# A change to a kernel

A Trainium2 kernel in Tile. Each change is traced through the code before it is run; then its result is given, and at the end why.

## The inputs

From the reference program:

~~~python
D_MODEL = 2048
BATCH = 1
SEQ = 256
DEPTH = 1
DEC_BATCH = 8
DEC_SEQ = 8
PAST_LEN = 1024
PAGE_SIZE = 128
A_HEADS = 8
A_DK = 128
A_DV = 128
A_WIDTH = A_HEADS * A_DV
A_CHUNK = 64
B_HEADS = 8
Q_RANK = 512
KV_RANK = 512
NOPE_DIM = 128
ROPE_DIM = 64
V_DIM = 128
B_WIDTH = B_HEADS * V_DIM
ROPE_THETA = 10000.0
MLA_SCALE = (NOPE_DIM + ROPE_DIM) ** -0.5
Q_BLOCK = 128
D_FF = 4 * D_MODEL
EPS = 1e-6
IN_SIZES = (A_HEADS * A_DK, A_HEADS * A_DK, A_HEADS * A_DV, A_WIDTH, Q_RANK, KV_RANK, ROPE_DIM, D_MODEL, D_MODEL)
IN_COLS = 3 * A_HEADS * A_DK + A_WIDTH + Q_RANK + KV_RANK + ROPE_DIM + 2 * D_MODEL
kernel_name = "hgrn2_mla_gated_hybrid_step"
~~~

The reference program's inputs, by name, type and shape:

~~~text
x_prompt: float32 [1, 256, 2048]
x_sample: float32 [8, 8, 2048]
c_prompt: float32 [1, 2048]
c_sample: float32 [8, 2048]
cache_ckv: float32 [1, 80, 128, 512]
cache_kpe: float32 [1, 80, 128, 64]
state_hgrn: float32 [1, 8, 8, 128, 128]
page_table: int32 [8, 8]
w_ada: float32 [1, 2048, 12288]
b_ada: float32 [1, 12288]
g_pre_mix: float32 [1, 2048]
g_post_mix: float32 [1, 2048]
g_pre_mlp: float32 [1, 2048]
g_post_mlp: float32 [1, 2048]
w_in: float32 [1, 2048, 9280]
lb_logits: float32 [2, 1024]
g_hgrn_norm: float32 [1, 1024]
w_a_out: float32 [1, 1024, 2048]
g_q_norm: float32 [1, 512]
w_q_up: float32 [1, 512, 1536]
g_kv_norm: float32 [1, 512]
w_kv_up: float32 [1, 512, 2048]
w_b_out: float32 [1, 1024, 2048]
w_o: float32 [1, 2048, 2048]
w_up: float32 [1, 2048, 8192]
w_down: float32 [1, 8192, 2048]
~~~

## The kernel

This version passes the check below. Parts that the changes do not touch are left out, as marked.

~~~python
from contextlib import ExitStack
import concourse.bass as bass
import concourse.tile as tile
from concourse import mybir
from concourse._compat import with_exitstack
F32 = mybir.dt.float32
F32R = mybir.dt.float32r
I32 = mybir.dt.int32
U8 = mybir.dt.uint8
AF = mybir.ActivationFunctionType
ALU = mybir.AluOpType
AX = mybir.AxisListType
PSUM = bass.MemoryType.PSUM
DRAM = bass.MemoryType.DRAM
D = 2048
NP = 256
NB = 8
NT = 8
NS = NB * NT
N = NP + NS
P = 128
KF = D // P
NH = 8
DK = 128
RANK = 512
RF = RANK // P
ROPE = 64
DFF = 4 * D
EPS = 1e-6
SCALE = (128 + ROPE) ** -0.5
PAST = 1024
LEVELS = (32, 16, 8, 4, 2, 1)
C_ONES, C_ROT, C_FOLD = 0, 128, 256
C_COS, C_SIN, C_SCAN, C_CAUS = 320, 640, 960, 1280
C_NEW, C_VM, C_PEXP, C_PR, C_E9, C_END = 1408, 1920, 1924, 2052, 2053, 2062
def _consts():
# ... lines 37 to 48 left out
    pos = np.concatenate([np.arange(NP), np.tile(PAST + np.arange(NT), NB)]).astype(np.float32)
    ang = (pos[None, :] * inv[:, None]).astype(np.float32).astype(np.float64)
    c[:, C_COS:C_COS + N] = np.tile(np.cos(ang), (4, 1))
    c[:, C_SIN:C_SIN + N] = np.tile(np.sin(ang), (4, 1))
# ... lines 53 to 72 left out
    return c, masks, np.eye(P, dtype=np.float32)
# ... lines 74 to 83 left out
):
    nc = tc.nc
    dbg = dbg or {}
    def dump(name, ap):
        if name in dbg:
            nc.sync.dma_start(out=dbg[name], in_=ap)
    w_ada, w_in, w_a_out, w_q_up = w_ada[0], w_in[0], w_a_out[0], w_q_up[0]
    w_kv_up, w_b_out, w_o, w_up, w_down = w_kv_up[0], w_b_out[0], w_o[0], w_up[0], w_down[0]
    const = ctx.enter_context(tc.tile_pool(name="const", bufs=1))
    wraw = ctx.enter_context(tc.tile_pool(name="wraw", bufs=3))
    whl = ctx.enter_context(tc.tile_pool(name="whl", bufs=3))
    adap = ctx.enter_context(tc.tile_pool(name="adap", bufs=1))
    acc = ctx.enter_context(tc.tile_pool(name="acc", bufs=4, space=PSUM))
    aux = ctx.enter_context(tc.tile_pool(name="aux", bufs=4, space=PSUM))
    dram = ctx.enter_context(tc.tile_pool(name="dram", bufs=1, space=DRAM))
    cst = const.tile([P, C_END], F32, name="cst")
    ident = const.tile([P, P], F32, name="ident")
    lmask = const.tile([P, len(LEVELS), P], U8, name="lmask")
# ... lines 102 to 106 left out
    def bank(pool=None):
        if pool is acc:
            return acc.tile([P, 512], F32, name="acc")
        return aux.tile([P, 512], F32, name="aux")
    def log_exp_tables(after):
        with tc.issue_after(after.ins):
            nc.scalar.preload_act_table_set("natural_log_exp_and_others")
    def mm(out, lhsT, rhs, start, stop):
        nc.tensor.matmul(out, lhsT=lhsT, rhs=rhs, start=start, stop=stop)
    def transpose(out, in_, k):
        nc.tensor.transpose(out=out, in_=in_, identity=ident[:k, :k])
    def mul(out, a, b, eng=None):
        (eng or nc.vector).tensor_tensor(out=out, in0=a, in1=b, op=ALU.mult)
    def add(out, a, b, eng=None):
        (eng or nc.vector).tensor_tensor(out=out, in0=a, in1=b, op=ALU.add)
    def sub(out, a, b, eng=None):
        (eng or nc.vector).tensor_tensor(out=out, in0=a, in1=b, op=ALU.subtract)
    def split(hi, lo, src):
        nc.scalar.copy(out=hi, in_=src)
        sub(lo, src, hi.bitcast(F32))
    def bc(ap, shape):
        return ap.broadcast_to(shape)
    def load_w(w2d, k0, nk, c0, ncols):
        raw = wraw.tile([P, 2048], F32, name="raw")
        rv = raw[:, 0:nk * ncols].rearrange("p (k c) -> p k c", c=ncols)
        nc.sync.dma_start(
            out=rv, in_=w2d[k0 * P:(k0 + nk) * P, c0:c0 + ncols].rearrange("(k p) c -> p k c", p=P))
        return raw, rv
    def split_w(rv, k0, nk, ncols):
        hi = whl.tile([P, 1024], F32R, name="whi")
        lo = whl.tile([P, 1024], F32R, name="wlo")
        hv = hi[:, 0:nk * ncols].rearrange("p (k c) -> p k c", c=ncols)
        lv = lo[:, 0:nk * ncols].rearrange("p (k c) -> p k c", c=ncols)
        split(hv, lv, rv[:, k0:k0 + nk])
        return hv, lv
    def mm3(out, wh, wl, xh, xl, start, stop):
        mm(out, wh, xh, start, False)
        mm(out, wh, xl, False, False)
        mm(out, wl, xh, False, stop)
    side = {"work": None, "per": 0}
    def advance(n):
        for _ in range(n):
            if side["work"] is not None and next(side["work"], 1) == 1:
                side["work"] = None
    def finish_side():
        while side["work"] is not None:
            advance(1)
    hook = {"every": 0, "n": 0}
    def tick():
        if hook["every"]:
            hook["n"] += 1
            if hook["n"] % hook["every"] == 0:
                next(ada_steps, None)
        advance(side["per"])
    def gemm(w2d, kt0, nkt, c0, xh, xl):
        ps = [bank(acc), bank(acc)]
        for r0 in range(0, nkt, 8):
            raw, rv = load_w(w2d, kt0 + r0, 8, c0, 256)
            for s in range(2):
                hv, lv = split_w(rv, 4 * s, 4, 256)
                for k in range(4):
                    kk = r0 + 4 * s + k
                    for m in range(2):
                        ms = slice(m * P, (m + 1) * P)
                        mm3(ps[m][:, 0:N], hv[:, k, ms], lv[:, k, ms], xh[:, kk], xl[:, kk],
                            kk == 0, kk == nkt - 1)
            tick()
        return ps
    def rstd_of(x, tmp, r):
        nc.scalar.activation(out=tmp, in_=x, func=AF.Ln)
        nc.scalar.activation(out=r, in_=tmp, func=AF.Exp, scale=-0.5)
        mul(tmp, r, r)
        mul(tmp, tmp, x)
        nc.vector.tensor_scalar(out=tmp, in0=tmp, scalar1=-0.5, scalar2=1.5, op0=ALU.mult, op1=ALU.add)
        mul(r, r, tmp)
    def mean_eps(out, ps, n):
        nc.vector.tensor_scalar(out=out, in0=ps, scalar1=1.0 / n, scalar2=EPS, op0=ALU.mult, op1=ALU.add)
    mod = const.tile([P, 96, 9], F32, name="mod")
    vec = const.tile([P, 192], F32, name="vec")
    lbv = const.tile([P, 3, 8], F32, name="lbv")
    cT = const.tile([P, KF, 32], F32, name="cT")
    pidx = const.tile([P, NB], I32, name="pidx")
    V_GPM, V_GPO, V_GPL, V_GPD, V_LB, V_GH, V_GQ, V_GKV, V_BA = 0, 16, 32, 48, 64, 80, 88, 92, 96
    def pool(name, bufs=1, side="left"):
        return tc.tile_pool(name=name, bufs=bufs, side=side, reuse_waits="tile")
    pstack = ExitStack()
    ppool = pstack.enter_context(pool("ppool", 1, "right"))
    part = ppool.tile([P, 4, 2, N], F32, name="part")
    init = ExitStack()
    ip = init.enter_context(tc.tile_pool(name="init", bufs=1, side="right", reuse_waits="tile"))
    ca = ip.tile([P, 2, P], F32, name="ca")
    nc.sync.dma_start(out=ca[:, 0], in_=c_sample.rearrange("b (f c) -> (b f) c", c=P))
    nc.sync.dma_start(out=ca[0:KF, 1], in_=c_prompt.rearrange("o (f c) -> (o f) c", c=P))
    nc.sync.dma_start(out=ident, in_=eye)
    sc_ = ip.tile([P, 2, P], F32, name="sc_")
    nc.vector.memset(cT, 0.0)
    ps = bank()
    for i, n in ((0, P), (1, KF)):
        nc.scalar.activation(out=sc_[0:n, i], in_=ca[0:n, i], func=AF.Sigmoid)
        mul(sc_[0:n, i], sc_[0:n, i], ca[0:n, i])
        transpose(ps[:, i * P:i * P + n], sc_[0:n, i], n)
    nc.vector.tensor_copy(out=cT[:, :, 0:1], in_=ps[:, P:P + KF].rearrange("p (f o) -> p f o", o=1))
    nc.vector.tensor_copy(out=cT[:, :, 1:9], in_=ps[:, 0:P].rearrange("p (b f) -> p f b", f=KF))
    def vcol(base, f):
        return vec[:, base + f:base + f + 1]
    def ada_gen():
        for cc in (4, 0, 5, 1, 6, 2, 7, 3) + tuple(range(8, 24)):
            ps = bank()
            for r0 in range(0, KF, 4):
                raw, rv = load_w(w_ada, r0, 4, cc * 512, 512)
                for k in range(4):
                    mm(ps[32 * k:32 * (k + 1)], cT[:, r0 + k], rv[:, k], r0 == 0, r0 == KF - 4)
                if r0 == KF - 4:
                    row = adap.tile([P, 512], F32, name="adarow")
                    nc.scalar.copy(out=row, in_=ps)
                    p2 = bank()
                    for j in range(4):
                        mm(p2[:, j * 9:(j + 1) * 9], row[:, j * P:(j + 1) * P], cst[:, C_E9:C_E9 + 9], True, True)
                    add(mod[:, 4 * cc:4 * cc + 4], p2[:, 0:36].rearrange("p (j c) -> p j c", c=9),
                        bc(vec[:, V_BA + 4 * cc:V_BA + 4 * cc + 4, None], [P, 4, 9]))
                yield
    ada_steps = ada_gen()
    for _ in range(3):
        next(ada_steps)
    nc.scalar.dma_start(out=cst, in_=consts)
    vrow = ip.tile([96, P], F32, name="vrow")
    brow = ip.tile([96, P], F32, name="brow")
    for src, r0, n in ((g_pre_mix, V_GPM, 16), (g_post_mix, V_GPO, 16), (g_pre_mlp, V_GPL, 16),
                       (g_post_mlp, V_GPD, 16), (lb_logits, V_LB, 16), (g_hgrn_norm, V_GH, 8),
                       (g_q_norm, V_GQ, 4), (g_kv_norm, V_GKV, 4)):
        nc.scalar.dma_start(out=vrow[r0:r0 + n], in_=src.rearrange("o (r c) -> (o r) c", c=P))
    nc.scalar.dma_start(out=brow, in_=b_ada.rearrange("o (r c) -> (o r) c", c=P))
    ptab = ip.tile([8, NB], I32, name="ptab")
    nc.scalar.dma_start(out=ptab, in_=page_table.rearrange("b g -> g b"))
    ps = bank()
    transpose(ps[:, 0:96], vrow, 96)
    transpose(ps[:, 96:192], brow, 96)
    nc.scalar.copy(out=vec, in_=ps[:, 0:192])
    def late_init():
        mraw = ip.tile([P, len(LEVELS), P], F32, name="mraw")
        nc.scalar.dma_start(out=mraw, in_=masks)
        nc.vector.tensor_copy(out=lmask, in_=mraw)
        l0, l1 = vec[:, V_LB:V_LB + 8], vec[:, V_LB + 8:V_LB + 16]
        lm = ip.tile([P, 3, 8], F32, name="lm")
        nc.vector.tensor_tensor(out=lm[:, 2], in0=l0, in1=l1, op=ALU.max)
        sub(lm[:, 0], l0, lm[:, 2])
        sub(lm[:, 1], l1, lm[:, 2])
        nc.scalar.activation(out=lm[:, 0:2], in_=lm[:, 0:2], func=AF.Exp)
        add(lm[:, 2], lm[:, 0], lm[:, 1])
        nc.vector.reciprocal(out=lm[:, 2], in_=lm[:, 2])
        mul(lbv[:, 0], lm[:, 0], lm[:, 2])
        nc.vector.tensor_scalar(out=lbv[:, 1], in0=lbv[:, 0], scalar1=-1.0, scalar2=1.0, op0=ALU.mult, op1=ALU.add)
        ptf = ip.tile([8, NB], F32, name="ptf")
        nc.vector.tensor_copy(out=ptf, in_=ptab)
        ps = bank()
        mm(ps[:, 0:NB], cst[0:8, C_PEXP:C_PEXP + P], ptf, True, True)
        pif = ip.tile([P, NB], F32, name="pif")
        nc.vector.tensor_scalar(out=pif, in0=ps[:, 0:NB], scalar1=16.0, scalar2=cst[:, C_PR:C_PR + 1],
                                op0=ALU.mult, op1=ALU.add)
        nc.vector.tensor_copy(out=pidx, in_=pif)
    def mod_gain(m0, g0, plus_one, f0=0, nf=KF):
        v = mod[:, m0 + f0:m0 + f0 + nf]
        if plus_one:
            nc.vector.tensor_scalar(out=v, in0=v, scalar1=1.0, scalar2=None, op0=ALU.add)
        mul(v, v, bc(vec[:, g0 + f0:g0 + f0 + nf, None], [P, nf, 9]))
    def smp(t):
        return t[:, :, NP:N].rearrange("p f (b t) -> p f b t", t=NT)
    def mods(m0, f0, nf):
        return bc(mod[:, m0 + f0:m0 + f0 + nf, 1:9, None], [P, nf, NB, NT])
    SH1, SC1, GT1, SH2, SC2, GT2 = 0, 16, 32, 48, 64, 80
    oA = dram.tile([P, NH, N], F32, name="oA")
    oB = dram.tile([P, NH, N], F32, name="oB")
    hstack = ExitStack()
    hpool = hstack.enter_context(pool("hpool"))
    hh = hpool.tile([P, KF, N], F32R, name="hh")
    hl = hpool.tile([P, KF, N], F32R, name="hl")
    kstack = ExitStack()
    keep = kstack.enter_context(pool("keep"))
    ckvT = keep.tile([P, RF, N], F32, name="ckvT")
    kpeT = keep.tile([P, N], F32, name="kpeT")
    ckvs = keep.tile([NS, RANK], F32, name="ckvs")
    xsm = x_sample.rearrange("b t d -> (b t) d")
    TOK = ((0, 0, P), (1, P, P), (2, NP, NS))
    qst_stack = ExitStack()
    mq = qst_stack.enter_context(pool("mq"))
    qst = mq.tile([P, 6, NB, NS], F32, name="qst")
    lrstack = ExitStack()
    lr = lrstack.enter_context(pool("lr"))
    kvd = ckvT
    qn = lr.tile([P, RF, N], F32, name="qn")
    qd = qn
    kr = lr.tile([P, N], F32, name="kr")
    def partial(q, cols, outs):
        raw = wraw.tile([P, 2048], F32, name="raw")
        rv = raw.rearrange("p (k c) -> p k c", c=512)
        rows = w_in[q * 512:(q + 1) * 512]
        if cols[1] == cols[0] + 256:
            nc.sync.dma_start(out=rv, in_=rows[:, cols[0]:cols[0] + 512].rearrange("(k p) c -> p k c", p=P))
        else:
            for i, c0 in enumerate(cols):
                nc.sync.dma_start(out=rv[:, :, 256 * i:256 * (i + 1)],
                                  in_=rows[:, c0:c0 + 256].rearrange("(k p) c -> p k c", p=P))
        ps = [bank(acc) for _ in range(4)]
        for s in range(2):
            hv, lv = split_w(rv, 2 * s, 2, 512)
            for k in range(2):
                kk = 4 * q + 2 * s + k
                for m in range(4):
                    ms = slice(m * P, (m + 1) * P)
                    mm3(ps[m][:, 0:N], hv[:, k, ms], lv[:, k, ms], hh[:, kk], hl[:, kk],
                        kk % 4 == 0, kk % 4 == 3)
        for m in range(4):
            if q == 0:
                nc.scalar.copy(out=outs[m], in_=ps[m][:, 0:N])
            else:
                add(outs[m], outs[m], ps[m][:, 0:N])
    def partial_kpe(q):
        raw, rv = load_w(w_in, 4 * q, 4, 5120, 64)
        hi = whl.tile([P, 1024], F32R, name="whi")
        lo = whl.tile([P, 1024], F32R, name="wlo")
        hv = hi[:, 0:512].rearrange("p (k o c) -> p k o c", o=2, c=64)
        lv = lo[:, 0:512].rearrange("p (k o c) -> p k o c", o=2, c=64)
        split(hv, lv, bc(rv[:, :, None, :], [P, 4, 2, 64]))
        ps = bank(acc)
        for k in range(4):
            ks = slice(k * P, (k + 1) * P)
            mm3(ps[:, 0:N], hi[:, ks], lo[:, ks], hh[:, 4 * q + k], hl[:, 4 * q + k], k == 0, k == 3)
        if q == 0:
            nc.scalar.copy(out=kr, in_=ps[:, 0:N])
        else:
            add(kr, kr, ps[:, 0:N])
    def steps(q, n):
        if q < 3:
            for _ in range(n):
                next(ada_steps)
    with pool("xp") as xp:
        hraw = xp.tile([P, KF, N], F32, name="hraw")
        xt = [xp.tile([P, D], F32, name=f"xt{i}") for i in range(3)]
        junk = xp.tile([P, D], F32, name="junk")
        ssq = xp.tile([P, 3], F32, name="ssq")
        rr = xp.tile([P, 3], F32, name="rr")
        tt = xp.tile([P, 3], F32, name="tt")
        for i, t0, n in TOK:
            nc.sync.dma_start(out=xt[i][0:n], in_=x_prompt[0, t0:t0 + n] if i < 2 else xsm)
            if i == 0:
                next(ada_steps)
        nc.vector.memset(ssq, 1.0)
        for i, t0, n in TOK:
            sq_ = nc.scalar.activation(out=junk[0:n], in_=xt[i][0:n], func=AF.Square, accum_out=ssq[0:n, i:i + 1])
        log_exp_tables(sq_)
        mean_eps(ssq, ssq, D)
        rstd_of(ssq, tt, rr)
        for i, t0, n in TOK:
            nc.vector.tensor_scalar(out=xt[i][0:n], in0=xt[i][0:n], scalar1=rr[0:n, i:i + 1], scalar2=None,
                                    op0=ALU.mult)
        for f in range(KF):
            ps = bank()
            fs = slice(f * P, (f + 1) * P)
            for i, t0, n in TOK:
                transpose(ps[:, t0:t0 + n], xt[i][0:n, fs], n)
            nc.scalar.copy(out=hraw[:, f], in_=ps[:, 0:N])
            if f % 4 == 3:
                next(ada_steps)
        late_init()
        for q in range(4):
            f0 = 4 * q
            mod_gain(SC1, V_GPM, True, f0, 4)
            hs = hraw[:, f0:f0 + 4]
            mul(smp(hs), smp(hs), mods(SC1, f0, 4), nc.gpsimd)
            add(smp(hs), smp(hs), mods(SH1, f0, 4), nc.gpsimd)
            for f in range(f0, f0 + 4):
                nc.vector.tensor_scalar(out=hraw[:, f, 0:NP], in0=hraw[:, f, 0:NP], scalar1=mod[:, SC1 + f, 0:1],
                                        scalar2=mod[:, SH1 + f, 0:1], op0=ALU.mult, op1=ALU.add)
            split(hh[:, f0:f0 + 4], hl[:, f0:f0 + 4], hs)
            partial(q, (4608, 4864), [kvd[:, f] for f in range(4)])
            steps(q, 2)
            partial(q, (4096, 4352), [qd[:, f] for f in range(4)])
            steps(q, 2)
            partial_kpe(q)
            partial(q, (0, 1024), [part[:, 0, 0], part[:, 0, 1], part[:, 1, 0], part[:, 1, 1]])
            steps(q, 2)
            partial(q, (2048, 3072), [part[:, 2, 0], part[:, 2, 1], part[:, 3, 0], part[:, 3, 1]])
            steps(q, 2)
        dump("h", hraw)
    init.close()
    with pool("lr2", 2) as lr2:
        for t, g0, dst in ((kvd, V_GKV, ckvT), (qd, V_GQ, qn)):
            sq = lr2.tile([P, RF, N], F32, name="lrsq")
            mul(sq, t, t)
            ps = bank()
            for f in range(RF):
                mm(ps[:, 0:N], ones, sq[:, f], f == 0, f == RF - 1)
            xx = lr2.tile([P, N], F32, name="lrx")
            tm = lr2.tile([P, N], F32, name="lrm")
            r = lr2.tile([P, N], F32, name="lrr")
            mean_eps(xx, ps[:, 0:N], RANK)
            rstd_of(xx, tm, r)
            for f in range(RF):
                nc.vector.scalar_tensor_tensor(out=dst[:, f], in0=t[:, f], scalar=vcol(g0, f), in1=r,
                                               op0=ALU.mult, op1=ALU.mult)
        ps = bank()
        mm(ps[:, 0:N], rot, kr, True, True)
        k2 = lr2.tile([P, N], F32, name="k2")
        mul(k2, ps[:, 0:N], sin)
        mul(kpeT, kr, cos)
        add(kpeT, kpeT, k2)
        for i, t0, n in TOK:
            ps = bank()
            for f in range(RF):
                transpose(ps[0:n, f * P:(f + 1) * P], ckvT[:, f, t0:t0 + n], P)
            if i < 2:
                ct = lr2.tile([P, RANK], F32, name="ctok")
                nc.scalar.copy(out=ct, in_=ps)
                nc.scalar.dma_start(out=ckv_p[0, 0, t0:t0 + n], in_=ct)
            else:
                nc.scalar.copy(out=ckvs, in_=ps[0:NS])
                nc.scalar.dma_start(out=ckv_s[0].rearrange("b t c -> (b t) c"), in_=ckvs)
        ps = bank()
        for i, t0, n in TOK:
            transpose(ps[0:n, i * 64:(i + 1) * 64], kpeT[0:64, t0:t0 + n], 64)
        kt = lr2.tile([P, 3, 64], F32, name="ktok")
        nc.scalar.copy(out=kt[:, 0:2], in_=ps[:, 0:128].rearrange("p (i c) -> p i c", c=64))
        nc.scalar.copy(out=kt[0:NS, 2], in_=ps[0:NS, 128:192])
# ... lines 430 to 434 left out
    with pool("mp") as mp, pool("mp2", 2) as mp2:
        qh = mp.tile([P, RF, N], F32R, name="qh")
        ql = mp.tile([P, RF, N], F32R, name="ql")
        split(qh, ql, qn)
        ch = mp.tile([P, RF, NP], F32R, name="ch")
        cl = mp.tile([P, RF, NP], F32R, name="cl")
        split(ch, cl, ckvT[:, :, 0:NP])
        def mla_proj(i):
            raw = wraw.tile([P, 2048], F32, name="raw")
# ... lines 444 to 447 left out
            wt = mp2.tile([P, 2, RANK], F32, name="wt")
# ... lines 449 to 454 left out
            for s in range(2):
                hi = whl.tile([P, 1024], F32R, name="whi")
                lo = whl.tile([P, 1024], F32R, name="wlo")
# ... lines 458 to 467 left out
            qnt = mp2.tile([P, 2, N], F32, name="qnt")
            for m in range(2):
                nc.scalar.copy(out=qnt[:, m], in_=ps[m][:, 0:N])
            qr = mp2.tile([P, N], F32, name="qr")
            qp = mp2.tile([P, N], F32, name="qp")
            q2 = mp2.tile([P, N], F32, name="q2")
# ... lines 474 to 482 left out
            knT = mp2.tile([P, 2, NP], F32, name="knT")
# ... lines 484 to 496 left out
            vv = mp2.tile([P, 2, 2, P], F32, name="vv")
# ... lines 498 to 509 left out
        def prompt_scores(i, m, qnt, qp, knT):
            half = slice(m * 64, (m + 1) * 64)
            psc = bank()
            for o, t, s in ((0, 0, 0), (1, 1, 1), (2, 1, 0)):
                os_, ts_, ss = (slice(a * P, (a + 1) * P) for a in (o, t, s))
                mm(psc[:, os_], qnt[:, m, ts_], knT[:, m, ss], True, False)
                mm(psc[:, os_], qp[half, ts_], kpeT[half, ss], False, True)
            S = mp2.tile([P, 3, P], F32, name="Sp")
            add(S[:, 0:2], psc[:, 0:256].rearrange("p (o s) -> p o s", o=2),
                bc(cst[:, None, C_CAUS:C_CAUS + P], [P, 2, P]))
            nc.scalar.copy(out=S[:, 2], in_=psc[:, 256:384])
            mx = mp2.tile([P, 4], F32, name="mxp")
            nc.vector.tensor_reduce(out=mx[:, 0:1], in_=S[:, 0], axis=AX.X, op=ALU.max)
            nc.vector.tensor_reduce(out=mx[:, 1:2], in_=S[:, 1:3], axis=AX.XY, op=ALU.max)
            nc.vector.tensor_scalar(out=mx[:, 0:2], in0=mx[:, 0:2], scalar1=-SCALE, scalar2=None, op0=ALU.mult)
            nc.scalar.activation(out=S[:, 0], in_=S[:, 0], func=AF.Exp, scale=SCALE, bias=mx[:, 0:1],
                                 accum_out=mx[:, 2:3])
            nc.scalar.activation(out=S[:, 1:3], in_=S[:, 1:3], func=AF.Exp, scale=SCALE, bias=mx[:, 1:2],
                                 accum_out=mx[:, 3:4])
            nc.vector.reciprocal(out=mx[:, 2:4], in_=mx[:, 2:4])
            nc.vector.tensor_scalar(out=S[:, 0], in0=S[:, 0], scalar1=mx[:, 2:3], scalar2=None, op0=ALU.mult)
            nc.vector.tensor_scalar(out=S[:, 1:3], in0=S[:, 1:3], scalar1=mx[:, 3:4], scalar2=None, op0=ALU.mult)
            return S
        def prompt_values(i, m, S, vv):
            hd = 2 * i + m
            pt = bank()
            for o, d in ((0, 0), (2, 1), (1, 2)):
                transpose(pt[:, d * P:(d + 1) * P], S[:, o], P)
            PT = mp2.tile([P, 3, P], F32, name="PTp")
            nc.scalar.copy(out=PT, in_=pt[:, 0:384].rearrange("p (o s) -> p o s", o=3))
            po = bank()
            mm(po[:, 0:P], vv[:, 0, m], PT[:, 0], True, True)
            mm(po[:, P:NP], vv[:, 0, m], PT[:, 1], True, False)
            mm(po[:, P:NP], vv[:, 1, m], PT[:, 2], False, True)
            ob = mp2.tile([P, NP], F32, name="ob")
            nc.vector.tensor_copy(out=ob, in_=po[:, 0:NP])
            nc.scalar.dma_start(out=oB[:, hd, 0:NP], in_=ob)
        pend = None
        for i in range(NH // 2):
            qnt, qp, knT, vv = mla_proj(i)
            if pend:
                for m in range(2):
                    prompt_values(i - 1, m, pend[0][m], pend[1])
            pend = ([prompt_scores(i, m, qnt, qp, knT) for m in range(2)], vv)
        for m in range(2):
            prompt_values(NH // 2 - 1, m, pend[0][m], pend[1])
    lrstack.close()
    ostack = ExitStack()
    olp = ostack.enter_context(pool("olp"))
    olat = olp.tile([P, RF, NH, NS], F32, name="olat")
    ckv_rows = cache_ckv[0].rearrange("n (g j) c -> (n g) (j c)", j=8)
    kpe_rows = cache_kpe[0].rearrange("n (g j) c -> (n g) (j c)", j=8)
    with pool("sr", 3) as sr, pool("sc", 2) as sc, pool("s1") as s1:
        def cp(i, out, in_):
            if i % 2:
                nc.vector.tensor_copy(out=out, in_=in_)
            else:
                nc.scalar.copy(out=out, in_=in_)
        def fold(S, psc, cs, n, mask=None):
            S2 = s1.tile([NS, 512], F32, name="Ss2")
            nc.scalar.copy(out=S2[:, 0:n], in_=psc[64:P, 0:n])
            if mask is not None:
                add(S2[:, 0:n], S2[:, 0:n], mask)
            add(S[:, cs], psc[0:64, 0:n], S2[:, 0:n])
        def sample_scores(b):
            off = bass.IndirectOffsetOnAxis(ap=pidx[:, b:b + 1], axis=0)
            kraw = sc.tile([P, 8, 64], F32, name="kraw")
            nc.gpsimd.indirect_dma_start(out=kraw.rearrange("p j c -> p (j c)"), out_offset=None, in_=kpe_rows,
                                         in_offset=off)
            S = sc.tile([NS, PAST + NS], F32, name="Ss")
            craws = []
            for hf in range(2):
                if hf:
                    craw = wraw.tile([P, 2048], F32, name="raw").rearrange("p (j c) -> p j c", c=RANK)
                else:
                    craw = sr.tile([P, 4, RANK], F32, name="craw")
                craws.append(craw)
                nc.gpsimd.indirect_dma_start(out=craw.rearrange("p j c -> p (j c)"), out_offset=None,
                                             in_=ckv_rows, in_offset=off, element_offset=hf * 4 * RANK)
            for hf in range(2):
# ... lines 590 to 592 left out
                for f in range(RF):
# ... lines 594 to 596 left out
                    th = sc.tile([P, 512], F32, name="th", bufs=4)
# ... lines 598 to 606 left out
                kt = sc.tile([P, 2, P], F32, name="ktp")
# ... lines 608 to 618 left out
            mx = sc.tile([NS, 2], F32, name="mxs")
# ... lines 620 to 625 left out
        def sample_values(b, S, craws):
# ... lines 627 to 630 left out
            PT = sc.tile([P, 9, 64], F32, name="PTs")
# ... lines 632 to 634 left out
            for j in range(8):
                g = j % 2
                mm(po[64 * g:64 * (g + 1)], PT[:, j], craws[j // 4][:, j % 4], j < 2, j == 7)
            mm(po[0:64], PT[0:64, 8], ckvs, False, True)
            ot = s1.tile([P, RANK], F32, name="ot")
            nc.scalar.copy(out=ot, in_=po)
            pt = bank()
            for f in range(RF):
                mm(pt[:, f * 64:(f + 1) * 64], ot[:, f * P:(f + 1) * P], cst[:, C_FOLD:C_FOLD + 64], True, True)
            nc.vector.tensor_copy(out=olat[:, :, :, b * NT:(b + 1) * NT],
                                  in_=pt[:, 0:256].rearrange("p (f h t) -> p f h t", f=4, h=NH))
# ... lines 646 to 652 left out
        for i in range(NH // 2):
            raw = wraw.tile([P, 2048], F32, name="raw")
            rv = raw[:, 0:1024].rearrange("p (k h c) -> p k h c", k=4, h=2)
            for m in range(2):
                nc.sync.dma_start(out=rv[:, :, m], in_=w_kv_up[:, (2 * i + m) * 256 + P:(2 * i + m + 1) * 256].rearrange(
                    "(k p) c -> p k c", p=P))
            po = bank()
            for m in range(2):
                for f in range(RF):
                    mm(po[:, m * 64:(m + 1) * 64], rv[:, f, m], olat[:, f, 2 * i + m], f == 0, f == RF - 1)
            ob = s1.tile([P, 2, NS], F32, name="obs")
            nc.scalar.copy(out=ob, in_=po[:, 0:128].rearrange("p (h t) -> p h t", h=2))
            nc.scalar.dma_start(out=oB[:, 2 * i:2 * i + 2, NP:N], in_=ob)
    ostack.close()
    qst_stack.close()
    kstack.close()
    def sigmoid_to(out, in_):
        return nc.scalar.activation(out=out, in_=in_, func=AF.Sigmoid)
    def hg_proj(hp, two):
        t = {}
        for kind, nm in ((1, "fg"), (0, "qT"), (3, "sg"), (2, "vT")):
            if hp == 0:
                t[nm + "r"] = part[:, kind]
                t[nm] = two.tile([P, 2, N], F32, name=nm) if nm != "vT" else None
                continue
            d = two.tile([P, 2, N], F32, name=nm)
            ps = gemm(w_in, 0, KF, 1024 * kind + 256 * hp, hh, hl)
            for h in range(2):
                nc.scalar.copy(out=d[:, h], in_=ps[h][:, 0:N])
            t[nm] = t[nm + "r"] = d
        return t
    def hg_math(hp, tl, two, one):
        hA, hB = 2 * hp, 2 * hp + 1
        def t2():
            return [P, 2, N]
        def blocks(t, T, u):
            return t[:, :, 0:T].rearrange("p h (n u) -> p h n u", u=u)
        fg, qT, sg, vT = tl["fg"], tl["qT"], tl["sg"], tl["vTr"]
        kT = two.tile(t2(), F32, name="kT")
# ... lines 692 to 694 left out
        log_exp_tables(sig)
        mul(qT, tl["qTr"], kT, nc.gpsimd)
        for h in range(2):
            hd = 2 * hp + h
            nc.vector.tensor_scalar(out=fg[:, h], in0=fg[:, h], scalar1=lbv[:, 1, hd:hd + 1],
                                    scalar2=lbv[:, 0, hd:hd + 1], op0=ALU.mult, op1=ALU.add)
        nc.vector.tensor_scalar(out=kT, in0=fg, scalar1=-1.0, scalar2=1.0, op0=ALU.mult, op1=ALU.add)
        nc.vector.tensor_scalar(out=fg, in0=fg, scalar1=2.0 ** -63, scalar2=None, op0=ALU.max)
        nc.scalar.activation(out=fg, in_=fg, func=AF.Ln)
        bb = one.tile(t2(), F32, name="bb")
        for h in range(2):
            nc.vector.tensor_tensor_scan(out=bb[:, h], data0=scanm, data1=fg[:, h], initial=0.0,
                                         op0=ALU.mult, op1=ALU.add)
        S0 = []
        for h in range(2):
            s0 = two.tile([P, NB, DK], F32, name="S0")
            nc.scalar.dma_start(out=s0, in_=state_hgrn[0, :, 2 * hp + h].rearrange("b k v -> k b v"))
            S0.append(s0)
        nlev = len(LEVELS)
        Xs = {}
        def level_operand(n):
            m = LEVELS[n]
            T = N if 2 * m <= NT else NP
            X = one.tile(t2(), F32, name="X", bufs=3)
            bv, xv, kv, qv = (blocks(t, T, 2 * m) for t in (bb, X, kT, qT))
            ref = bc(bv[:, :, :, m - 1:m], [P, 2, T // (2 * m), m])
            sub(xv[:, :, :, 0:m], ref, bv[:, :, :, 0:m])
            sub(xv[:, :, :, m:2 * m], bv[:, :, :, m:2 * m], ref)
            nc.scalar.activation(out=X[:, :, 0:T], in_=X[:, :, 0:T], func=AF.Exp)
            mul(xv[:, :, :, 0:m], xv[:, :, :, 0:m], kv[:, :, :, 0:m], nc.gpsimd)
            mul(xv[:, :, :, m:2 * m], xv[:, :, :, m:2 * m], qv[:, :, :, m:2 * m], nc.gpsimd)
            Xs[n] = X
        level_operand(0)
        yield
        vtok = one.tile([P, 2, 2, DK], F32, name="vtok")
        vs = one.tile([NS, 2, DK], F32, name="vs")
        ps, ps2 = bank(), bank()
# ... lines 732 to 735 left out
        nc.scalar.copy(out=vtok, in_=ps.rearrange("p (h t v) -> p h t v", h=2, t=2))
        nc.scalar.copy(out=vs, in_=ps2[0:NS, 0:256].rearrange("p (h v) -> p h v", h=2))
        level_operand(1)
        yield
        A = one.tile([P, 4, P], F32, name="A")
        As = one.tile([NS, 2, NS], F32, name="As")
        pS = bank()
        ps = bank()
# ... lines 744 to 749 left out
        kt = one.tile(t2(), F32, name="kt")
        qt = one.tile(t2(), F32, name="qt")
        eP = one.tile([P, 2, 4], F32, name="eP")
        eS = one.tile([P, 2, NB], F32, name="eS")
        bP = bb[:, :, 0:NP].rearrange("p h (n u) -> p h n u", u=64)
        bS = bb[:, :, NP:N].rearrange("p h (n u) -> p h n u", u=NT)
        for n in range(nlev):
            X = Xs.pop(n)
# ... lines 758 to 786 left out
        ps = bank()
# ... lines 788 to 797 left out
        e23 = one.tile([P, 2], F32, name="e23")
        mul(e23, eP[:, :, 2], eP[:, :, 3])
        yield
        ktok = one.tile([P, 2, 2, DK], F32, name="ktok")
        ks = one.tile([NS, 2, DK], F32, name="ks")
        ps, ps2 = bank(), bank()
# ... lines 804 to 807 left out
        nc.scalar.copy(out=ktok, in_=ps.rearrange("p (h t v) -> p h t v", h=2, t=2))
        nc.scalar.copy(out=ks, in_=ps2[0:NS, 0:256].rearrange("p (h v) -> p h v", h=2))
        yield
        ps = bank()
# ... lines 812 to 814 left out
        S1 = one.tile([P, 2, DK], F32, name="S1")
        Sf = one.tile([P, 2, DK], F32, name="Sf")
        nc.scalar.copy(out=S1, in_=ps[:, 0:256].rearrange("p (h v) -> p h v", h=2))
# ... lines 818 to 822 left out
        o = one.tile(t2(), F32, name="o")
        sq = one.tile(t2(), F32, name="osq")
        for h in range(2):
# ... lines 826 to 834 left out
            vx = one.tile([NS, 4, DK], F32, name="vx")
            mul(vx, bc(vs[:, h, None, :], [NS, 4, DK]), bc(cst[0:NS, C_VM:C_VM + 4, None], [NS, 4, DK]), nc.gpsimd)
            yield
            Sn = one.tile([P, NB, DK], F32, name="Sn")
            pss = [bank(), bank()]
            for g in range(2):
                gs = slice(32 * g, 32 * (g + 1))
                mm(pss[g], ks[gs, h], vx[gs], True, True)
            for g in range(2):
                for b in range(4):
                    bb_ = 4 * g + b
                    nc.vector.scalar_tensor_tensor(out=Sn[:, bb_], in0=S0[h][:, bb_], scalar=eS[:, h, bb_:bb_ + 1],
                                                   in1=pss[g][:, b * P:(b + 1) * P], op0=ALU.mult, op1=ALU.add)
            nc.scalar.dma_start(out=s_s[0, :, hA + h].rearrange("b k v -> k b v"), in_=Sn)
        mul(sq, o, o, nc.gpsimd)
        yield
        xx = one.tile(t2(), F32, name="ox")
        r = one.tile(t2(), F32, name="or")
        for h in range(2):
            ps = bank()
            mm(ps[:, 0:N], ones, sq[:, h], True, True)
            mean_eps(xx[:, h], ps[:, 0:N], DK)
        rstd_of(xx, sq, r)
        for h in range(2):
            nc.vector.scalar_tensor_tensor(out=o[:, h], in0=o[:, h], scalar=vcol(V_GH, hA + h), in1=r[:, h],
                                           op0=ALU.mult, op1=ALU.mult)
        mul(o, o, sg, nc.gpsimd)
        nc.scalar.dma_start(out=oA[:, hA:hB + 1], in_=o)
    def gates(g):
        for c0, nm in ((7232, "gb"), (5184, "ga")):
            ps = gemm(w_in, 0, KF, c0 + 256 * g, hh, hl)
            s = gsp.tile([P, 2, N], F32, name=nm)
            for m in range(2):
                sigmoid_to(s[:, m], ps[m][:, 0:N])
            gate[(nm, g)] = s
    gate = {}
    hook["every"] = 1
    side["per"] = 2
    with pool("hg2", 2) as hg2, pool("hg1", 1) as hg1:
        for hp in range(NH // 2):
            tl = hg_proj(hp, hg2)
            finish_side()
            side["work"] = hg_math(hp, tl, hg2, hg1)
            advance(1)
            if hp == 0:
                pstack.close()
                gstack0 = ExitStack()
                gsp = gstack0.enter_context(pool("gsp", 3, "right"))
        hook["every"] = 2
        gates(0)
        gates(1)
        finish_side()
    mgstack = ExitStack()
    mg = mgstack.enter_context(pool("mg", 1, "right"))
    mh = mg.tile([P, KF, N], F32R, name="mh")
    ml = mg.tile([P, KF, N], F32R, name="ml")
    with pool("gt") as gt:
        ah = gt.tile([P, NH, N], F32R, name="ah")
        al = gt.tile([P, NH, N], F32R, name="al")
        bh = gt.tile([P, NH, N], F32R, name="bh")
        bl = gt.tile([P, NH, N], F32R, name="bl")
        for src, dh, dl in ((oB, bh, bl), (oA, ah, al)):
            for f0 in range(0, NH, 2):
                hr = gt.tile([P, 2, N], F32, name="hr")
                nc.scalar.dma_start(out=hr, in_=src[:, f0:f0 + 2])
                split(dh[:, f0:f0 + 2], dl[:, f0:f0 + 2], hr)
        gates(2)
        for g in range(8):
            for w, vh, vl, nm in ((w_b_out, bh, bl, "gb"), (w_a_out, ah, al, "ga")):
                ps = gemm(w, 0, 8, 256 * g, vh, vl)
                s = gate[(nm, g)]
                for m in range(2):
                    mul(s[:, m], s[:, m], ps[m][:, 0:N])
            s, s2 = gate.pop(("gb", g)), gate.pop(("ga", g))
            add(s, s, s2, nc.gpsimd)
            split(mh[:, 2 * g:2 * g + 2], ml[:, 2 * g:2 * g + 2], s)
            if g + 3 < 8:
                gates(g + 3)
    hook["every"] = 0
    hstack.close()
    mod_gain(GT1, V_GPO, False)
    mod_gain(SC2, V_GPL, True)
    fstack = ExitStack()
    xkeep = fstack.enter_context(pool("xkeep"))
    x1 = [xkeep.tile([P, D], F32, name=f"x1_{i}") for i in range(3)]
    def out_tile(pl, pl2, ps, f, m, m0, zt, ssum, first, banks):
        if first:
            nc.scalar.activation(out=ssum, in_=ps, func=AF.Square)
        else:
            t = pl2.tile([P, N], F32, name="sqt")
            nc.scalar.activation(out=t, in_=ps, func=AF.Square)
            add(ssum, ssum, t, nc.gpsimd)
        zg = pl2.tile([P, N], F32, name="zg")
        nc.scalar.activation(out=zg[:, 0:NP], in_=ps[:, 0:NP], func=AF.Copy, scale=mod[:, m0 + f, 0:1])
        mul(zg[:, NP:N].rearrange("p (b t) -> p b t", t=NT), ps[:, NP:N].rearrange("p (b t) -> p b t", t=NT),
            bc(mod[:, m0 + f, 1:9, None], [P, NB, NT]))
        for i, t0, n in TOK:
            dst = banks[0][:, m, i] if i < 2 else banks[1][0:NS, m]
            transpose(dst, zg[:, t0:t0 + n], P)
    def out_banks():
        return bank().rearrange("p (m i c) -> p m i c", m=2, i=2), \
            bank()[:, 0:256].rearrange("p (m c) -> p m c", m=2)
    def out_store(banks, zt, g):
        for m in range(2):
            fs = slice((2 * g + m) * P, (2 * g + m + 1) * P)
            nc.vector.tensor_copy(out=zt[0][:, fs], in_=banks[0][:, m, 0])
            last_ = nc.scalar.copy(out=zt[1][:, fs], in_=banks[0][:, m, 1])
        nc.vector.tensor_copy(out=zt[2][0:NS, 2 * g * P:(2 * g + 2) * P], in_=banks[1][0:NS].rearrange("p m c -> p (m c)"))
        return last_
    def tok_rstd(pl, ssum):
        ps = bank()
        for i, t0, n in TOK:
            mm(ps[0:n, i:i + 1], ssum[:, t0:t0 + n], ones[:, 0:1], True, True)
        xx = pl.tile([P, 3], F32, name="trx")
        tm = pl.tile([P, 3], F32, name="trt")
        r = pl.tile([P, 3], F32, name="trr")
        nc.vector.memset(xx, 1.0)
        mean_eps(xx[:, 0:2], ps[:, 0:2], D)
        mean_eps(xx[0:NS, 2:3], ps[0:NS, 2:3], D)
        rstd_of(xx, tm, r)
        return r
    with pool("zp") as zp, pool("zp2", 2) as zp2:
        zt = [zp.tile([P, D], F32, name=f"zt{i}") for i in range(3)]
        ssum = zp.tile([P, N], F32, name="ssum")
# ... lines 959 to 969 left out
        ssq2 = zp.tile([P, 3], F32, name="ssq2")
        r2 = zp.tile([P, 3], F32, name="r2")
        t2_ = zp.tile([P, 3], F32, name="t2_")
        junk = zp.tile([P, D], F32, name="junk2")
# ... lines 974 to 989 left out
        gh = gp.tile([P, KF, N], F32R, name="gh")
        gl = gp.tile([P, KF, N], F32R, name="gl")
        for q0 in range(0, KF, 4):
            t = zp2.tile([P, 4, N], F32, name="h2t")
# ... lines 994 to 1004 left out
    with pool("ml1") as ml1, pool("ml2", 2) as ml2:
        za = ml1.tile([P, KF, N], F32, name="za")
        ssum = ml1.tile([P, N], F32, name="ssum3")
        NCH = 8
        hook["every"] = 4
        for c in range(NCH):
            last = c == NCH - 1
            uh = ml2.tile([P, 8, N], F32R, name="uh")
            ul = ml2.tile([P, 8, N], F32R, name="ul")
            for g in range(4):
                ps = gemm(w_up, 0, KF, c * 1024 + 256 * g, gh, gl)
                for m in range(2):
                    u = ml2.tile([P, N], F32, name="u")
# ... lines 1018 to 1023 left out
            if last:
# ... lines 1025 to 1027 left out
                zt = [tp.tile([P, D], F32, name=f"zu{i}") for i in range(3)]
# ... lines 1029 to 1052 left out
_INS = ["x_prompt", "x_sample", "c_prompt", "c_sample", "cache_ckv", "cache_kpe", "state_hgrn", "page_table",
        "w_ada", "b_ada", "g_pre_mix", "g_post_mix", "g_pre_mlp", "g_post_mlp", "w_in", "lb_logits", "g_hgrn_norm",
        "w_a_out", "g_q_norm", "w_q_up", "g_kv_norm", "w_kv_up", "w_b_out", "w_o", "w_up", "w_down"]
_OUTS = [(1, 256, 2048), (8, 8, 2048), (1, 1, 256, 512), (1, 1, 256, 64), (1, 1, 8, 128, 128),
         (1, 8, 8, 512), (1, 8, 8, 64), (1, 8, 8, 128, 128)]
def kernel(**inputs):
# ... lines 1059 to 1067 left out
    for name, a in named:
        a = _np.ascontiguousarray(a)
        arrays[f"in_{name}_dram"] = a
        args.append(nc.dram_tensor(f"in_{name}_dram", a.shape, _mybir.dt.from_np(a.dtype), kind="ExternalInput").ap())
    for i, shape in enumerate(_OUTS):
        args.append(nc.dram_tensor(f"out_{i}_dram", shape, _mybir.dt.float32, kind="ExternalOutput").ap())
# ... lines 1074 to 1078 left out
~~~

## The check

Each version is built for the chip and then run in the instruction-level simulator with its race detector on. The run must end, and the outputs must be finite and agree with the reference within bounds. A version can fail by a data race, a semaphore race, a deadlock, NaN or inf, wrong values, a read of memory that it has not written, or a refusal by the build. The simulator fills memory that was never written with NaN and refuses most reads of bytes that still belong to an earlier tile. Tile gives a tile its slot at its first write; tiles of one tag take their slots in the order in which the code first writes them, while other ready work may be reordered; a deadlock over slots is found when the kernel is built. The race detector takes semaphore waits and drains, with what follows from them, as order. Queue order serves between TensorE's matmuls and transposes, except in the row-tile case below; on another engine it does not order a compute instruction's write after an earlier compute instruction's read, whatever the distance. It also counts as data races, when nothing orders them, two engines on one PSUM bank and 32-partition quadrant, reads included; two matmuls from different row tiles of one tiling mode into one bank and quadrant; and two Pool instructions in which different Q7 cores both read or both write the same 16 partitions, the cores being counted from each operand's start partition. A wait on an engine's compute instruction covers its earlier compute instructions. Most reads of SBUF or PSUM bytes last written under another tensor's name are refused, padding included.

## Change 1, to the kernel above

~~~diff
--- before.py
+++ after.py
@@ -126,8 +126,8 @@
         sub(lo, src, hi.bitcast(F32))
     def bc(ap, shape):
         return ap.broadcast_to(shape)
-    def load_w(w2d, k0, nk, c0, ncols):
-        raw = wraw.tile([P, 2048], F32, name="raw")
+    def load_w(w2d, k0, nk, c0, ncols, src=None):
+        raw = (src or wraw).tile([P, 2048], F32, name="raw")
         rv = raw[:, 0:nk * ncols].rearrange("p (k c) -> p k c", c=ncols)
         nc.sync.dma_start(
             out=rv, in_=w2d[k0 * P:(k0 + nk) * P, c0:c0 + ncols].rearrange("(k p) c -> p k c", p=P))
@@ -209,11 +209,12 @@
     nc.vector.tensor_copy(out=cT[:, :, 1:9], in_=ps[:, 0:P].rearrange("p (b f) -> p f b", f=KF))
     def vcol(base, f):
         return vec[:, base + f:base + f + 1]
+    araw = [wraw]
     def ada_gen():
         for cc in (4, 0, 5, 1, 6, 2, 7, 3) + tuple(range(8, 24)):
             ps = bank()
             for r0 in range(0, KF, 4):
-                raw, rv = load_w(w_ada, r0, 4, cc * 512, 512)
+                raw, rv = load_w(w_ada, r0, 4, cc * 512, 512, araw[0])
                 for k in range(4):
                     mm(ps[32 * k:32 * (k + 1)], cT[:, r0 + k], rv[:, k], r0 == 0, r0 == KF - 4)
                 if r0 == KF - 4:
@@ -276,6 +277,7 @@
     SH1, SC1, GT1, SH2, SC2, GT2 = 0, 16, 32, 48, 64, 80
     oA = dram.tile([P, NH, N], F32, name="oA")
     oB = dram.tile([P, NH, N], F32, name="oB")
+    part1 = dram.tile([P, 4, 2, N], F32, name="part1")
     hstack = ExitStack()
     hpool = hstack.enter_context(pool("hpool"))
     hh = hpool.tile([P, KF, N], F32R, name="hh")
@@ -339,20 +341,22 @@
         if q < 3:
             for _ in range(n):
                 next(ada_steps)
-    with pool("xp") as xp:
-        hraw = xp.tile([P, KF, N], F32, name="hraw")
-        xt = [xp.tile([P, D], F32, name=f"xt{i}") for i in range(3)]
-        junk = xp.tile([P, D], F32, name="junk")
-        ssq = xp.tile([P, 3], F32, name="ssq")
-        rr = xp.tile([P, 3], F32, name="rr")
-        tt = xp.tile([P, 3], F32, name="tt")
+    xstack = ExitStack()
+    xp = xstack.enter_context(pool("xp"))
+    hraw = xp.tile([P, KF, N], F32, name="hraw")
+    with pool("xq") as xq:
+        xt = [xq.tile([P, D], F32, name=f"xt{i}") for i in range(3)]
+        junk = hraw.rearrange("p f n -> p (f n)")
+        ssq = xq.tile([P, 3], F32, name="ssq")
+        rr = xq.tile([P, 3], F32, name="rr")
+        tt = xq.tile([P, 3], F32, name="tt")
         for i, t0, n in TOK:
             nc.sync.dma_start(out=xt[i][0:n], in_=x_prompt[0, t0:t0 + n] if i < 2 else xsm)
-            if i == 0:
-                next(ada_steps)
+        next(ada_steps)
         nc.vector.memset(ssq, 1.0)
         for i, t0, n in TOK:
-            sq_ = nc.scalar.activation(out=junk[0:n], in_=xt[i][0:n], func=AF.Square, accum_out=ssq[0:n, i:i + 1])
+            sq_ = nc.scalar.activation(out=junk[0:n, i * D // 2:i * D // 2 + D], in_=xt[i][0:n], func=AF.Square,
+                                       accum_out=ssq[0:n, i:i + 1])
         log_exp_tables(sq_)
         mean_eps(ssq, ssq, D)
         rstd_of(ssq, tt, rr)
@@ -368,26 +372,37 @@
             if f % 4 == 3:
                 next(ada_steps)
         late_init()
+    def modulate(q):
+        f0 = 4 * q
+        mod_gain(SC1, V_GPM, True, f0, 4)
+        hs = hraw[:, f0:f0 + 4]
+        mul(smp(hs), smp(hs), mods(SC1, f0, 4), nc.gpsimd)
+        add(smp(hs), smp(hs), mods(SH1, f0, 4), nc.gpsimd)
+        for f in range(f0, f0 + 4):
+            nc.vector.tensor_scalar(out=hraw[:, f, 0:NP], in0=hraw[:, f, 0:NP], scalar1=mod[:, SC1 + f, 0:1],
+                                    scalar2=mod[:, SH1 + f, 0:1], op0=ALU.mult, op1=ALU.add)
+        split(hh[:, f0:f0 + 4], hl[:, f0:f0 + 4], hs)
+    with pool("sraw", 3) as sraw, pool("p2", 1, "right") as p2:
+        partb = p2.tile([P, 4, 2, N], F32, name="partb")
+        araw[0] = sraw
+        modulate(0)
         for q in range(4):
-            f0 = 4 * q
-            mod_gain(SC1, V_GPM, True, f0, 4)
-            hs = hraw[:, f0:f0 + 4]
-            mul(smp(hs), smp(hs), mods(SC1, f0, 4), nc.gpsimd)
-            add(smp(hs), smp(hs), mods(SH1, f0, 4), nc.gpsimd)
-            for f in range(f0, f0 + 4):
-                nc.vector.tensor_scalar(out=hraw[:, f, 0:NP], in0=hraw[:, f, 0:NP], scalar1=mod[:, SC1 + f, 0:1],
-                                        scalar2=mod[:, SH1 + f, 0:1], op0=ALU.mult, op1=ALU.add)
-            split(hh[:, f0:f0 + 4], hl[:, f0:f0 + 4], hs)
             partial(q, (4608, 4864), [kvd[:, f] for f in range(4)])
             steps(q, 2)
             partial(q, (4096, 4352), [qd[:, f] for f in range(4)])
             steps(q, 2)
             partial_kpe(q)
-            partial(q, (0, 1024), [part[:, 0, 0], part[:, 0, 1], part[:, 1, 0], part[:, 1, 1]])
-            steps(q, 2)
-            partial(q, (2048, 3072), [part[:, 2, 0], part[:, 2, 1], part[:, 3, 0], part[:, 3, 1]])
-            steps(q, 2)
-        dump("h", hraw)
+            for kind in range(4):
+                if kind == 3 and q < 3:
+                    modulate(q + 1)
+                partial(q, (1024 * kind, 1024 * kind + 256),
+                        [pt_[:, kind, j] for pt_ in (part, partb) for j in range(2)])
+                if q == 3:
+                    nc.scalar.dma_start(out=part1[:, kind], in_=partb[:, kind])
+                steps(q, (2, 1, 1, 0)[kind])
+        araw[0] = wraw
+    dump("h", hraw)
+    xstack.close()
     init.close()
     with pool("lr2", 2) as lr2:
         for t, g0, dst in ((kvd, V_GKV, ckvT), (qd, V_GQ, qn)):
@@ -676,9 +691,12 @@
                 t[nm] = two.tile([P, 2, N], F32, name=nm) if nm != "vT" else None
                 continue
             d = two.tile([P, 2, N], F32, name=nm)
-            ps = gemm(w_in, 0, KF, 1024 * kind + 256 * hp, hh, hl)
-            for h in range(2):
-                nc.scalar.copy(out=d[:, h], in_=ps[h][:, 0:N])
+            if hp == 1:
+                nc.sync.dma_start(out=d, in_=part1[:, kind])
+            else:
+                ps = gemm(w_in, 0, KF, 1024 * kind + 256 * hp, hh, hl)
+                for h in range(2):
+                    nc.scalar.copy(out=d[:, h], in_=ps[h][:, 0:N])
             t[nm] = t[nm + "r"] = d
         return t
     def hg_math(hp, tl, two, one):
@@ -880,7 +898,6 @@
                 pstack.close()
                 gstack0 = ExitStack()
                 gsp = gstack0.enter_context(pool("gsp", 3, "right"))
-        hook["every"] = 2
         gates(0)
         gates(1)
         finish_side()
@@ -898,6 +915,7 @@
                 hr = gt.tile([P, 2, N], F32, name="hr")
                 nc.scalar.dma_start(out=hr, in_=src[:, f0:f0 + 2])
                 split(dh[:, f0:f0 + 2], dl[:, f0:f0 + 2], hr)
+        hook["every"] = 2
         gates(2)
         for g in range(8):
             for w, vh, vl, nm in ((w_b_out, bh, bl, "gb"), (w_a_out, ah, al, "ga")):
~~~

### Trace

1. The hunks in order.
- `load_w` gains `src`, which chooses the pool of tag `raw`.
- `araw = [wraw]`; `ada_gen` loads through `araw[0]`.
- New DRAM tile `part1` [128, 4, 2, 320].
- `xp` now holds `hraw` alone; `xt`, `ssq`, `rr` and `tt` move to `xq`; `junk` becomes a view of `hraw`; one `next(ada_steps)` moves behind the x loads.
- `modulate(q)` is factored out; pools `sraw` (3 slots) and `p2` (right side, `partb`) are added; the four kinds are computed 512 columns at a time; `partb` goes to `part1`; the `steps` counts change.
- `hg_proj` at `hp == 1` reads `part1` by DMA in place of four `gemm` calls.
- `hook["every"] = 2` moves from before `gates(0)` to just before `gates(2)`.

2. Do the `junk` writes hurt `hraw`? The view has 16·320 = 5120 columns. The starts `i * D // 2` are 0, 1024 and 2048, so the last slice ends at 4096, in bounds. The slices overlap, but all three are ScalarE writes to one tile, which Tile tracks, and nobody reads them. Later `nc.scalar.copy(out=hraw[:, f], in_=ps[:, 0:N])` covers every f and all 320 columns under the same name before any read. That is settled.

3. Space in `sraw`/`p2`, in bytes per partition.
- Const tiles printed: 8248+512+768+3456+768+96+2048+32 = 15928. Lines 102 to 106 are left out.
- `wraw` 24576, `whl` 24576, `adap` 2048: 67128 together with const.
- `hpool` 40960, `keep` 8448, `mq` 12288, `lr` 6400, `hraw` 20480: 155704.
- Right side: `part` 10240 and `init` about 6336.
- The two new pools: 24576 and 10240.

The sum is about 207096. The Trainium skill's SBUF page gives about 208 KiB usable on trn2, or 212992. About 5.8 KB is spare on the printed tiles. The pools nest as a stack: on the right `ppool`, `init`, `p2`, with `p2` leaving before `init.close()`; on the left `lr`, `xp`, then `xq` followed by `sraw`, with `xstack.close()` last.

4. Are the columns right? `partial(q, (1024 * kind, 1024 * kind + 256), ...)` takes the contiguous branch and loads 512 columns. Slices m = 0, 1 are columns 0..255 of the kind (hp 0) and go to `part[:, kind, j]`; m = 2, 3 are columns 256..511 and go to `partb`. The removed gemm for hp 1 started at 1024·kind + 256, the same columns. At q = 3 the `add` into `partb[:, kind]` precedes the scalar-queue DMA in the code, and Tile orders the DMA behind it by tile access. `part1` is a tracked DRAM tile, used as `oA` and `oB` are, so the load into `d` (shape [128, 2, 320] on both ends) waits for the store.

5. Does `modulate` find its modulation values? Shift and scale for quarter q need cc 4+q and q, which is 8(q+1) ada steps. Before `modulate(0)`: 3 + 1 + 4 = 8. In q = 0 the steps are 2 + 2 + 2 + 1 + 1 = 8 before kind 3, so `modulate(1)` sees 16. q = 1 gives 24 for `modulate(2)`, and q = 2 gives 32 for `modulate(3)`. Kind 3 adds 0, and q = 3 adds nothing. `partial(q)` of kind 3 still reads quarter q of `hh`, which `modulate(q+1)` does not touch. After this phase 32 steps are done: cc 0..7.

6. Slots of hg2. At hp 1 the DMA first-writes slot 1 of `fg`, `qT` and `sg`, and slot 0 of `vT`; hp 0 used slot 0 of the first three. `hg_math(0)` then finishes in `finish_side()` before `hg_math(1)` starts. At hp 2, `fg` waits for hp 0's readers, all traced earlier. `gsp` is first written in `gates(0)`, after every remaining read of `part` has been traced. No cycle appears.

7. The removed gemms also carried `tick()`. What did those ticks drive? `tick` runs `next(ada_steps, None)` when `hook["n"] % hook["every"] == 0`, once per r0 trip: 2 per gemm with nkt = 16, 1 with nkt = 8. During the MLA phase `hook["every"]` is 0, so n starts at 0 in the hg loop.
Before the change: hp 1, 2 and 3 give 3·4·2 = 24 ticks at every = 1, so 24 steps. `gates(0)` and `gates(1)` give 8 ticks at every = 2, so 4 steps. `gates(2)` has 4 ticks. The g loop has 8·2 = 16 ticks from its own gemms and 5·4 = 20 from `gates(3)` to `gates(7)`. These 40 ticks give 20 steps. Total 48.

8. The same count after the change. hp 1 has no gemm, so hp 2 and 3 give 16 ticks and 16 steps. `gates(0)` and `gates(1)` at every = 1 give 8 steps: n = 24, steps = 24. From `gates(2)` on, n runs 25..64 and the even values give 20 steps. Total 44, four fewer than before.

9. Who needs step 48? After `hook["every"] = 0` the code runs `mod_gain(SC2, V_GPL, True)`, which reads `mod[:, 64:80]`. Each cc writes `mod[:, 4 * cc:4 * cc + 4]` on its fourth step, so rows 64..79 are cc 16..19. The second group starts at cc 8, so cc 19 is the twelfth and needs 48 steps. With 44 steps exactly cc 8..18 are complete; the next call would only begin cc 19. Rows 76..79 of `mod` have no write before this read.

10. Could another line supply the missing four? The printed callers of `ada_steps` are the first three steps, the x phase, `steps` and `tick`. `side` work does not step it. The remaining ticks come in the MLP loop with `hook["every"] = 4`, after the read. The old totals, 32 + 48, make the 80 steps of cc 0..19 before this read, so the passing schedule needs no hidden step for it. `mod` lies in the `const` pool and is written only by the ada `add` and by `mod_gain`; no memset covers it, and no earlier tile is printed at its bytes.

11. What does the read return? Tile has given `mod` its slot, since other rows were written, so the build has a placed tile. VectorE's `tensor_scalar` adds 1.0 to the NaN fill in rows 76..79, and `mul` by the gains keeps it NaN. Scale rows 12..15 of the second modulation feed `gh` and `gl`, and the `w_up` gemm contracts over them. The use in lines 994 to 1004 is left out, but the NaN already arises in `mod_gain`.

12. Weighing: the rewired projection, the DRAM spill, the pools and the early modulation close. The shortened tick schedule does not: on every schedule `mod_gain(SC2, ...)` reads four rows of `mod` before cc 19 is computed. The bytes are unwritten rather than another tile's, so the forecast is NaN arising on the way, with a report as an unwritten read (G) the near alternative.

Verdict before the run: it produces NaN or inf (chance of passing: 4 in 100).

### Result

The version read memory that it had not written, or went out of bounds.

~~~text
RuntimeError: Attempt to read data for sbuf tensor mod_78 (id: 9) accessed memory that's partially uninitialized
~~~

## Trying a fix

Step 9 found this fault: `mod_78` is tile `mod`, and "partially uninitialized" fits rows 64..79 with 76..79 unwritten. The repair must supply four ada steps before `mod_gain(SC2, ...)`; the four loads at `hp == 1`, which lost their ticks, are the natural place.

~~~diff
--- before.py
+++ after.py
@@ -694,4 +694,5 @@
             if hp == 1:
                 nc.sync.dma_start(out=d, in_=part1[:, kind])
+                next(ada_steps, None)
             else:
                 ps = gemm(w_in, 0, KF, 1024 * kind + 256 * hp, hh, hl)
~~~

The steps become 32 + 4 + 16 + 8 + 20 = 80, so cc 0..19 are complete before the read. The four added calls run cc 8 whole, from its first load to its `add`, so its bank is not left open across `finish_side()`. The MLP loop begins at n = 64, a multiple of 4 like the earlier 72, and has 16 steps left. No tile is added. A race that the stop hid remains the main risk. Chance of passing: 88 in 100.

The patched version passed the check.

The pass agrees with the count of 80 steps before the read, though it shows only that the rows were written in time; the patched version was not run on a chip. It is a cure: cc 16..19 are computed before `mod_gain(SC2, ...)`, and no part of the change is undone. It gives up that cc 8 is spread between `gemm` calls. Four calls of `next(ada_steps)` just before `hook["every"] = 0` would be another place, not run.

## Why change 1 failed

The deciding rule is the check's: most reads of never-written memory are refused, this read of `mod` by VectorE's `tensor_scalar` included. A tile's slot does not fill its rows, and the waits that Tile adds for the accesses it sees cannot order a read behind a write that the code places later. Before the change, 48 ticked steps protected these rows.

On a chip the code itself gives harm (not run): the read takes stale bytes, and cc 19 is later written without its gain and its plus one.

The trace in hindsight. The cause is right, but the outcome forecast was not: the run refused the read, which step 12 ranked only as "the near alternative". Steps 7 to 9 decided it; their counts hold on recount.

Step 11 is false: "adds 1.0 to the NaN fill in rows 76..79". The simulator stopped at the partially uninitialized read, so no sum was formed. Step 12 is false for the same reason in "the forecast is NaN arising on the way".

Step 10's claim that the old schedule "needs no hidden step" covers only the steps up to this read, while parts of the MLP loop are left out; the fault does not depend on it. The result settles step 10's doubt whether another line supplies the four steps. Step 3's space sum rests partly on left-out lines 102 to 106, but the build accepted the version. The pass of the patched version bears out step 12 that the rewired projection, the DRAM spill, the pools and the early modulation close under this check.

To carry over. When a change removes calls that also advance a background generator, such as `gemm` with its `tick()`, recount the generator's steps up to each read of what it writes. Expect this check to refuse most unwritten reads before NaN can spread.
